# A change to a kernel

A Trainium2 kernel in raw Bass. Each change is traced through the code before it is run; then its result is given, and at the end why.

## The inputs

From the reference program:

~~~python
D_MODEL = 1024
BATCH = 1
SEQ = 1024
DEPTH = 1
N_HEADS = 8
HEAD_DIM = 64
ATT_WIDTH = N_HEADS * HEAD_DIM
PATTERNS = ((128, 1), (512, 4), (2048, 16))
SSM_GROUPS = 16
SSM_GROUP_CH = 16
SSM_WIDTH = SSM_GROUPS * SSM_GROUP_CH
SSM_STATE = 64
D_FF = 2048
CONV_W = 3
IN_WIDTH = 3 * ATT_WIDTH + SSM_WIDTH + 2 * D_MODEL
EPS = 1e-6
NEG_INF = -1e30
CHUNK = 128
A_GROUPS = 8
A_WIDTH = 512
A_HEAD = A_WIDTH // A_GROUPS
B_WIDTH = 512
CONV_WIDTH = 3
C_WIDTH = 512
POOL_WINDOWS = (2, 4, 8, 16)
C_GROUP = C_WIDTH // len(POOL_WINDOWS)
IN_TOTAL = 3 * A_WIDTH + 4 * B_WIDTH + 2 * C_WIDTH + 3 * D_MODEL
RMS_EPS = 1e-6
LN_EPS = 1e-5
_first_inputs = second_inputs
_narrow_inputs = second_inputs
_drawn_inputs = setup_inputs
def setup_inputs(seed=0):
    out = dict(first_inputs(seed))
    for name, value in second_inputs(seed + 1).items():
        if name != "x":
            out[name + "_2"] = value
    return out
def setup_inputs(seed=0):
    import zlib
    import numpy as np
    out = dict(_drawn_inputs(seed))
    spreads = {}
    factors = {'g_mix': 8.0,
     'b_gate': 8.0,
     'a_re': 64.0,
     'a_im': 46.8,
     'log_dt': 55.544,
     'b_re': 64.0,
     'b_im': 57.88,
     'c_re': 64.0,
     'c_im': 58.752,
     'b_glu': 8.0,
     'g_ffn': 5.034,
     'b_conv': 7.328}
    for name, (base, spread) in spreads.items():
        noise = np.random.default_rng([zlib.crc32(name.encode()), seed]).standard_normal(out[name].shape)
        drawn = base * np.exp(spread * noise) if base else spread * noise
        out[name] = __import__('jax').numpy.asarray(drawn.astype(out[name].dtype))
    for name, factor in factors.items():
        out[name] = (out[name] * factor).astype(out[name].dtype)
    return out
~~~

## The kernel

This version passes the check below. Parts that the changes do not touch are left out, as marked.

~~~python
from contextlib import ExitStack, contextmanager
import numpy as np
import concourse.bass as bass
from concourse import mybir
ACT = mybir.ActivationFunctionType
ALU = mybir.AluOpType
F32 = mybir.dt.float32
F32R = mybir.dt.float32r
P = 128
T = 1024
D = 1024
KD = D // P
HALF = 512
NB = 256
HEADS, HD = 8, 64
ATT = HEADS * HD
KA = ATT // P
# ... lines 18 to 28 left out
QB = T // P
# ... lines 30 to 34 left out
N_US, N_QKV, N_GATE, N_PROJ, N_OUT, N_FFN = 0, 1, 7, 15, 19, 23
# ... lines 36 to 52 left out
N_ADA_EARLY, N_ADA = 8, 24
SUMMED = 2
ADA_PARTS = ((0, 0, 4), (0, 4, 7), (0, 7, 8), (1, 0, 3), (1, 3, 8))
CONSTS = 7
ADA_DONE = 2
S5_PE = dict(cct_done=1, drive_done=2, taps_done=4, bu_ready=5, local_done=7, y_done=8, glu_done=10)
S5_DVE = dict(lrdt_ready=1, angle_ready=2, zeros_ready=3, krylov_ready=4, ct_ready=6, read_out_ready=7, bu_read=8, x_ready=10, y_read=11, y_gated=13, y_low=15)
S5_ACT = dict(dt_ready=1, turn_ready=3, drive_ready=4, taps_ready=6, yc_ready=7, y_active=9, sig_ready=11, y_high=13)
# ... lines 61 to 70 left out
    return sum(k in kinds for k in KIND[:n + 1])
# ... lines 72 to 77 left out
    at, out = 0, {}
# ... lines 79 to 82 left out
AHEAD = 3
# ... lines 84 to 90 left out
class Steps:
    def __init__(self, eng, sem):
        self.eng, self.sem, self.base, self.n = eng, sem, 0, 0
    def __call__(self, ins):
        ins.then_inc(self.sem, 1)
        self.n += 1
        self.eng.wait_ge(self.sem, self.base + self.n)
# ... lines 98 to 104 left out
        self.base, self.n = start + trips * per, 0
def constants():
# ... lines 107 to 112 left out
    slopes = np.float32(-8.0) * np.float32(2.0) ** -np.arange(1, HEADS + 1, dtype=np.float32)
    bias = np.float32(delta)[None] * slopes[:, None, None] + np.float32(log8)[None]
    inv = np.stack([1.0 / np.minimum(np.arange(1, 17), w) for w in WINDOWS])
    return dict(
        k_ident=np.eye(P, dtype=np.float32),
        k_bias=np.ascontiguousarray(bias, np.float32),
        k_inv=np.ascontiguousarray(np.broadcast_to(inv[None], (P, 4, 16)), np.float32),
    )
# ... lines 121 to 127 stand in the diff
        fence = ctx.enter_context(nc.sbuf_tensor("fence", [P, (nc.sbuf_top - base) // 4], F32))
        act_h = at("act_h", [P, KD, T], 0, F32R)
        act_l = at("act_l", [P, KD, T], 32 * kib, F32R)
        w_h = at("w_h", [P, 2, KD, NB], 64 * kib, F32R)
        w_l = at("w_l", [P, 2, KD, NB], 80 * kib, F32R)
# ... lines 133 to 142 left out
        ident = keep("ident", [P, P])
# ... lines 144 to 146 left out
        mod = keep("mod", [P, 48])
# ... lines 148 to 214 left out
        k_hh = at("k_hh", [P, 2, T], 104 * kib, F32R)
        k_ll = at("k_ll", [P, 2, T], 112 * kib, F32R)
        v_st = at("v_st", [P, 2, QB, P], 120 * kib)
# ... lines 218 to 233 stand in the diff
        o_h = at("o_h", [P, KA, T], 112 * kib, F32R)
# ... lines 235 to 245 stand in the diff
        w7_h = at("w7_h", [P, NPRE, KD // 2, P], 64 * kib, F32R)
        w7_l = at("w7_l", [P, NPRE, KD // 2, P], 80 * kib, F32R)
        sums_s = at("sum1", [P, KD // 2, P], 78 * kib), at("sum2", [P, KD // 2, P], 94 * kib)
        sums_f = at("sum1_f", [P, KD // 2, P], late), at("sum2_f", [P, KD // 2, P], late + 2 * kib)
        tsum = [at("tb12", [P, KD // 2, 4, HALF], 96 * kib, F32R), at("tb34", [P, KD // 2, 4, HALF], two, F32R)]
        tsum_f = [at("tb12_f", [P, KD // 2, 4, HALF], 96 * kib), at("tb34_f", [P, KD // 2, 4, HALF], two)]
# ... lines 252 to 254 left out
        r3 = at("r3", [P, 4, T], three)
        y_t = at("y_t", [P, KD, T], 160 * kib)
        o_row = at("o_row", [P, 2, D], 192 * kib)
# ... lines 258 to 271 stand in the diff
        op_d = nc.dram_tensor("operand_scratch", [3, 2, K2, P, T], F32).ap()
        sg_d = nc.dram_tensor("sg_scratch", [K2, P, T], F32).ap()
        h_d = nc.dram_tensor("h_scratch", [KD, P, T], F32).ap()
        h2_d = nc.dram_tensor("h2_scratch", [KD, P, T], F32).ap()
        f_d = nc.dram_tensor("f_scratch", [2, 2 * KD, P, T], F32).ap()
# ... lines 277 to 282 stand in the diff
        ys_d = nc.dram_tensor("ys_scratch", [2, P, T], F32).ap()
        taps_d = nc.dram_tensor("taps_scratch", [GROUPS, GCH, 2 * CHUNK - 1, GCH], F32).ap()
# ... lines 285 to 291 stand in the diff
            ln_var ln_std y_ready otr2 ostd orow
            prod_done sum_done w7_high w7_done p_copied q_done r_done c_done c11_act c11_dve g2_sig u_act z_act x_used
            op_high op_low t_sum t_high t_low hs_sq hs_used r1_done sig_used p_read x2_scaled""".split()
        s = {n: ctx.enter_context(nc.semaphore(n)) for n in names}
        def pair(name, n=2):
            return [ctx.enter_context(nc.semaphore(f"{name}{i}")) for i in range(n)]
        ada_in, w_in_, ws_in = pair("ada_in"), pair("w_in"), pair("ws_in")
        gate_out, gate_back = pair("gate_out"), pair("gate_back")
        qkv_out, head_in, bias_in, v_in = pair("qkv_out"), pair("head_in"), pair("bias_in"), pair("v_in")
        h_back, x2_back, row_out = pair("h_back"), pair("x2_back"), pair("row_out")
        x_in, dt_in = pair("x_in", QB // 2), ctx.enter_context(nc.semaphore("dt_in"))
# ... lines 303 to 310 left out
            return 16 + count
        def later(count):
# ... lines 313 to 318 stand in the diff
        assert n_a == P
        def col_a(name, j=0, n=1):
            return cols_a[:, at_a[name] + j:at_a[name] + j + n]
        def col_b(name, j=0, n=1):
            return cols_b[:, at_b[name] + j:at_b[name] + j + n]
        def weights(name, col, n=NB, row=0, k=KD):
            w = a[name][0]
            return w[row:row + k * P, :].rearrange("(k p) n -> p k n", p=P)[:, :, col]
        def slot(i):
            return ps[:, i, :]
# ... lines 329 to 381 left out
        def _(sp):
            sp.dma_start(ident[:], a["k_ident"]).then_inc(s["const_in"], 16)
# ... lines 384 to 394 left out
            def ada_part_in(i):
                h, lo, hi = ADA_PARTS[i]
# ... lines 397 to 399 left out
            def first(k, col):
                sp.dma_start(raw[:, k, :, :], weights("w_in", bass.ds(col, NB))).then_inc(w_in_[k], 16)
            def first_half_of(half, done):
                lo = half * KD // 2
# ... lines 404 to 476 left out
            def head(h):
                e, row = h % 2, slice(HD * (h % 2), HD * (h % 2) + HD)
                for half in range(2):
                    dst = slice(HD * half, HD * half + HD)
                    sp.dma_start(q2[dst, e, :].bitcast(F32), qk_d[h // 2, row, :]).then_inc(head_in[e], 16)
                    sp.dma_start(k_ll[dst, e, :].bitcast(F32), qk_d[KA + h // 2, row, :]).then_inc(head_in[e], 16)
            def head_bias(h):
                sp.dma_start(bias[:, h % 2, :], a["k_bias"][h]).then_inc(bias_in[h % 2], 16)
            def values_of(pair):
                sp.dma_start(v_st[:, pair % 2], v_d[:, :, P * pair:P * pair + P].rearrange("t p n -> p t n"))\
                  .then_inc(v_in[pair % 2], 16)
            def ada(b, half):
                sp.dma_start((ada_hi if half else ada_lo)[:],
                             weights("w_ada", bass.ds((N_ADA_EARLY + b) * NB, NB), row=half * D // 2, k=KD // 2))\
                  .then_inc(ada_in[half], 16)
            def proj(j):
# ... lines 493 to 495 left out
                sp.dma_start(raw[:, n % 2, 0:KA, :],
                             weights("w_proj_att", bass.ds(j * NB, NB), k=KA)).then_inc(w_in_[n % 2], 16)
                sp.dma_start(raw[:, n % 2, KA:KA + 2, :],
                             weights("w_proj_ssm", bass.ds(j * NB, NB), k=2)).then_inc(ws_in[n % 2], 16)
# ... lines 500 to 502 left out
            sp.wait_ge(qkv_out[0], 16 * (KA // 2 + 1))
# ... lines 504 to 511 left out
            for ch in range(2):
                sp.wait_ge(s["s5_act"], S5_ACT["y_high"] + ch)
# ... lines 514 to 518 left out
            for k in range(2):
                sp.wait_ge(qkv_out[k], 16 * (KA + 1))
# ... lines 521 to 524 left out
            for t in range(NT):
                k = t // 4 + 1
                if t % 4 == 1 and k < N_ADA - N_ADA_EARLY:
                    sp.wait_ge(s["ada_half"], k)
                    ada(k, 0)
                if t % 4 == 2 and k < N_ADA - N_ADA_EARLY:
                    sp.wait_ge(s["ada_summed"], SUMMED + k)
# ... lines 532 to 538 stand in the diff
                m = t // NH + 3
                if t % NH == 3:
                    if m < KD:
# ... lines 542 to 547 stand in the diff
                    sp.wait_ge(s["sm_ready"], AHEAD + NH * (h - 1))
                    head(h)
                    head_bias(h)
            sp.wait_ge(s["s_ready"], NT)
            sp.wait_ge(s["y_spill"], 64)
            for ch in range(2):
                sp.dma_start(ys_h[:, ch, :].bitcast(F32), ysh_d[ch]).then_inc(s["y_in"], 16)
                sp.dma_start(ys_l[:, ch, :].bitcast(F32), ysl_d[ch]).then_inc(s["y_in"], 16)
            def gates(j):
                for th in range(2):
                    sp.wait_ge(gate_out[th], AHEAD + 16 * (KD + 2 * j + 2))
                for cg in range(2):
# ... lines 560 to 567 stand in the diff
                gates(j)
                if j == 2:
                    load(N_OUT, 1, "w_out", 0)
            load(N_OUT + 1, 0, "w_out", NB)
            sp.wait_ge(s["h_out"], 16)
# ... lines 573 to 594 left out
            for n in range(NF):
# ... lines 596 to 599 left out
                if n == NF - 1:
                    sp.wait_ge(*beyond(f_out, 32 * (KD - 1)))
# ... lines 602 to 609 left out
            sp.wait_ge(*beyond(h2_out, 32))
# ... lines 611 to 620 left out
            sp.wait_ge(*beyond(f_out, 32 * KD))
# ... lines 622 to 635 left out
            sp.dma_start(ln_g[:], a["ln_g_2"].partition_broadcast(P).rearrange("p a n -> p (a n)")).then_inc(s["late_in"], 16)
            sp.dma_start(ln_b[:], a["ln_b_2"].partition_broadcast(P).rearrange("p a n -> p (a n)")).then_inc(s["late_in"], 16)
# ... lines 638 to 893 left out
        def _(pe):
# ... lines 895 to 907 left out
            def product(dst, k, cg, kc, high, low, kw=0, rest=None, each=None):
                for th in range(2):
                    last = product_half(dst, k, cg, kc, high, low, th, kw, None if th else rest, None if th else each)
                return last
            def product_pair(slots, k, kc, high, low, ready, base=0, split=None, head=None, within={}):
                for c in range(kc):
# ... lines 914 to 922 left out
                    else:
                        pe.wait_ge(ready, base + (c + 1))
# ... lines 925 to 964 left out
            def gate_part(i):
                g, part = i // 2, i % 2
                j, th = g // 2, g % 2
                n = N_GATE + j // 2
                if j % 2 == 0 and th == 0 and part == 0:
                    split_done(n)
                if part == 0:
                    pe.wait_ge(s["gate_read"], AHEAD + g)
# ... lines 973 to 979 stand in the diff
            def group_rows(g):
                return slice(NSTATE * (g % 2), NSTATE * (g % 2) + NSTATE)
            def s5_columns():
                for m in range(2):
                    for h in range(2):
                        last = nc.tensor.transpose(slot(3)[:, P * (2 * m + h):P * (2 * m + h) + P],
                                                   cc[:, m, h].rearrange("p a n -> p (a n)"), ident[:])
# ... lines 987 to 1003 left out
            def s5_in():
                pe.wait_ge(s["s5_act"], S5_ACT["drive_ready"] + 1)
# ... lines 1006 to 1031 left out
            pe.wait_ge(s["const_in"], 16)
            pe.wait_ge(c_in, 16)
            nc.tensor.transpose(slot(3)[:, 0:KD], c_row[:], ident[0:KD, 0:KD]).then_inc(s["colt"], 1)
            for t in range(QB):
                pe.wait_ge(x_in[t // 2], 16)
                if t == 3:
                    pe.wait_ge(s["c_ready"], 2)
# ... lines 1039 to 1052 left out
            def ada(dst, part):
                for cg in range(2):
                    last = nc.tensor.matmul(dst[:, cg:cg + 1], part[:, P * cg:P * cg + P], ones[:, 0:1], start=True, stop=True)
                return last
            ada_dst = ps[0:4, 2, 0:HALF]
            def ada_rows(i):
                h, lo, hi = ADA_PARTS[i]
# ... lines 1060 to 1063 left out
            def ada_scales(h, done):
                pe.wait_ge(s["ada_summed"], h + 1)
                nc.tensor.matmul(ada_dst, one_of[:, 0, :], ada_sum[:], start=False, stop=True, skip_group_check=True)\
                  .then_inc(done, 1)
            def ada_columns(h):
                pe.wait_ge(s["c_ready"], 3 + h)
# ... lines 1070 to 1072 left out
                last.then_inc(s["ada_done"], 1)
# ... lines 1074 to 1076 left out
            nc.tensor.transpose(slot(3)[:, P:P + n_b], rows[0:n_b, 1, :], ident[0:n_b, 0:n_b]).then_inc(s["colt"], 1)
# ... lines 1078 to 1083 left out
            pe.wait_ge(s["colt_read"], 1)
# ... lines 1085 to 1101 left out
            def glu():
                pe.wait_ge(s["s5_act"], S5_ACT["y_active"] + 1)
# ... lines 1104 to 1115 left out
            pe.wait_ge(s["qkv_read"], AHEAD + 6 * KA)
            def scores(t):
                h, qb = tiles[t]
# ... lines 1119 to 1121 left out
                if t >= 2:
                    pe.wait_ge(s["sm_ready"], AHEAD + t - 1)
                n = (qb + 1) * P
                for c0 in range(0, n, HALF):
                    w = min(HALF, max(2 * P, n - c0))
                    for k in (k_hh, k_ll):
                        last = nc.tensor.matmul(slot(t % 2)[:, c0:c0 + w], q2[:, e, P * qb:P * qb + P],
                                                k[:, e, c0:c0 + w], start=(k is k_hh), stop=(k is k_ll))
                last.then_inc(s["s_ready"], 1)
            def transposes(t):
# ... lines 1132 to 1204 stand in the diff
                split_done(N_PROJ + j)
                for cg in range(2):
# ... lines 1207 to 1216 stand in the diff
            split_done(N_OUT + 1)
            pe.wait_ge(s["proj_read"], AHEAD + KD)
            for cg in range(2):
                product(slot(2 + cg), 0, cg, KD, act_h, act_l).then_inc(s["gemm"], 1)
# ... lines 1221 to 1489 left out
        def _(act):
# ... lines 1491 to 1519 left out
            def norm_high(before, tok, buf, shift, after={}, first=None, place=None):
                for c in range(KD):
# ... lines 1522 to 1527 left out
                    A.activation(dst, src, ACT.Identity, bias=shift(c) if shift else 0.0).then_inc(s["hi_ready"], 1)
                    if c in after:
                        after[c]()
            def second_half_and_turns():
# ... lines 1532 to 1534 left out
                A.activation(turn[:, 1], prep[:, 2, :, :], ACT.Sin).then_inc(s["s5_act"], 1)
            act.wait_ge(s["mod_ready"], 1)
            act.wait_ge(s["head0"], 1)
            A.activation(act_h[:, 0, 0:HALF], nrm[:, 0, 0:HALF], ACT.Identity, bias=mod[:, 0:1]).then_inc(s["head0"], 1)
            norm_high(0, slice(0, T), lambda c: nrm[:, c % 2, :], lambda c: mod[:, c:c + 1], {3: second_half_and_turns},
                      first=slice(HALF, T))
            act.wait_ge(s["h_out"], 16)
            act.wait_ge(s["u_ready"], KD)
            for cg in range(2):
                act.wait_ge(s["gemm"], cg + 1)
                A.activation(us[:, cg, :].rearrange("p (t k) -> p k t", t=CHUNK),
                             slot(cg).rearrange("p (k t) -> p k t", t=CHUNK), ACT.Copy).then_inc(s["us_ready"], 1)
            def qkv(j):
# ... lines 1548 to 1550 left out
                for th in range(2):
# ... lines 1552 to 1556 left out
                    A.activation(qkv_st[:, k, tok], slot(0)[:, tok], ACT.Copy).then_inc(s["qkv_read"], 1)
# ... lines 1558 to 1564 left out
            def matrices():
                for i in range(2):
                    act.wait_ge(s["s5_pe"], S5_PE["drive_done"] + i)
                    A.activation(drive[:, 4 * i:4 * i + 4].rearrange("p j m n -> p (j m n)"), slot(1 + i), ACT.Copy)\
                     .then_inc(s["s5_act"], 1)
                act.wait_ge(s["s5_pe"], S5_PE["taps_done"])
                A.activation(taps_s[:].rearrange("p (j g) c -> p g j c", g=2),
                             slot(3).rearrange("p (g j c) -> p g j c", g=2, c=GCH)[:, :, 0:STILES, :], ACT.Copy)\
                 .then_inc(s["s5_act"], 1)
            def chunks_out():
                for i in range(2):
                    act.wait_ge(s["s5_pe"], S5_PE["y_done"] + i)
                    A.activation(y_c[:].rearrange("p (j g) k -> p g j k", g=2)[:, i],
                                 slot(1 + i).rearrange("p (j k) -> p j k", j=STILES), ACT.Copy)\
                     .then_inc(s["s5_act"], 1)
            def gelu():
                for ch in range(2):
                    act.wait_ge(s["s5_dve"], S5_DVE["y_read"] + ch)
                    A.activation(yg[:, ch, :], yg[:, ch, :], ACT.Gelu_apprx_tanh).then_inc(s["s5_act"], 1)
            def glu():
                for o in range(2):
                    act.wait_ge(s["s5_pe"], S5_PE["glu_done"] + o)
                    A.activation(sig[:, o, :], slot(2 + o), ACT.Sigmoid, bias=col_a("b_glu", o)).then_inc(s["s5_act"], 1)
            def y_high():
                act.wait_ge(s["s5_dve"], S5_DVE["y_gated"] + 1)
                for o in range(2):
                    A.activation(ysh_st[:, o, :].rearrange("p (k t) -> p k t", t=CHUNK),
                                 yg[:, o, :].rearrange("p (t k) -> p k t", t=CHUNK), ACT.Copy).then_inc(s["s5_act"], 1)
            behind = {1: matrices, 5: chunks_out, 7: gelu, 8: glu, 9: y_high}
            for j in range(3 * KA):
                qkv(j)
# ... lines 1596 to 1616 stand in the diff
            def gate_logits(g):
                j, th = g // 2, g % 2
                if g >= 2:
                    act.wait_ge(gate_out[g % 2], AHEAD + 16 * (g // 2))
                if th:
# ... lines 1622 to 1636 stand in the diff
            for t in range(NT):
                if t + 1 < NT:
                    transposed(t + 1)
                if t % 2 == 0 and t < NT - 2:
                    gate_logits(t // 2)
                if t + 2 < NT:
# ... lines 1643 to 1658 stand in the diff
                act.wait_ge(s["mix_ready"], c + 1)
                A.activation(act_h[:, c, :], mix[:, 0, :], ACT.Copy).then_inc(s["mh_ready"], 1)
# ... lines 1661 to 1689 left out
            def weights_high(i, o):
# ... lines 1691 to 1704 left out
                A.activation(w7_h[:, SLOTS[o]], src, ACT.Copy).then_inc(s["w7_high"], 1)
            def part(n, i, func, sem, dst=None):
# ... lines 1707 to 1719 left out
            def copies(n, o):
                if o == 0:
# ... lines 1722 to 1724 left out
                    A.activation(quad(n, 0), bank_of(n, "a"), ACT.Copy).then_inc(s["p_copied"], 1)
                else:
                    act.wait_ge(s["prod_done"], NPRE * n + 3)
                    A.activation(quad(n, 3), bank_of(n, "e"), ACT.Copy).then_inc(s["p_copied"], 1)
# ... lines 1729 to 1922 left out
        def _(dve):
# ... lines 1924 to 1930 left out
            v.tensor_copy(cols_b[:, 0:n_b], slot(3)[:, P:P + n_b]).then_inc(s["colt_read"], 1)
            dve.wait_ge(s["colt_read"], 1)
            def modulation(lo, hi, src):
                return v.tensor_tensor(mod[:, lo:hi], src, col_a("b_ada", lo, hi - lo), ALU.add)
# ... lines 1935 to 1941 left out
            def ada_early(i):
                h, lo, hi = ADA_PARTS[i]
# ... lines 1944 to 1989 left out
            def norm(before, tok, buf, g, shift, rstd, after={}, first=None, head=None, early=None):
                def part(c, x):
# ... lines 1992 to 2157 left out
            for o in range(2):
                dve.wait_ge(s["s5_act"], S5_ACT["sig_ready"] + 1)
                v.tensor_tensor(yg[:, o, :], yg[:, o, :], sig[:, o, :], ALU.mult).then_inc(s["s5_dve"], 1)
            def smallest(t):
                h, qb = tiles[t]
                n = (qb + 1) * P
# ... lines 2164 to 2174 stand in the diff
                                       op0=ALU.add, op1=ALU.min,
                                       accum_out=neg_max[:, t % 4:t % 4 + 1]).then_inc(s["sm_ready"], 1)
# ... lines 2177 to 2198 stand in the diff
                        dve.wait_ge(ada_in[c // (KD // 2)], 16 * (k + 1))
                    if c == 0:
                        if k >= 2:
                            dve.wait_ge(s["ada_done"], ADA_DONE + k - 1)
                        step(v.tensor_scalar(part, w, c_act[:, 0:1], None, ALU.mult))
                        continue
                    ins = v.scalar_tensor_tensor(part, w, c_act[:, c:c + 1], part, ALU.mult, ALU.add)
# ... lines 2206 to 2208 left out
                    elif c == KD - 1:
                        ins.then_inc(s["ada_summed"], 1)
                    else:
                        step(ins)
            for o in range(2):
                dve.wait_ge(s["s5_act"], S5_ACT["y_high"] + o)
                v.tensor_tensor(ysl_st[:, o, :].rearrange("p (k t) -> p k t", t=CHUNK),
# ... lines 2216 to 2224 stand in the diff
            near_half(0)
# ... lines 2226 to 2242 stand in the diff
            v.scalar_tensor_tensor(gain[:, 1], mod[:, 4 * KD:5 * KD], 1.0, col_a("g_ffn", 0, KD), ALU.add, ALU.mult)\
             .then_inc(s["mod_ready"], 1)
            with step.loop(2, 4) as i:
                for b in range(2):
                    for cg in range(2):
# ... lines 2248 to 2255 stand in the diff
                        dve.wait_ge(s["mh_ready"], 4 * i + c + 1)
                        v.tensor_tensor(act_l[:, bass.ds(4 * i + c, 1), :].rearrange("p a n -> p (a n)"), mix[:, 0, :],
                                        act_h[:, bass.ds(4 * i + c, 1), :].rearrange("p a n -> p (a n)").bitcast(F32),
                                        ALU.subtract).then_inc(s["merged_ready"], 1)
# ... lines 2260 to 2301 left out
            def token_sums(phase, b):
                first, x11, x12, x21, x22 = tsum_f[1], *(tsum_f[0][:, b, i, :] for i in range(4))
# ... lines 2304 to 2306 left out
                else:
                    dve.wait_ge(*beyond(h2_out, 32))
# ... lines 2309 to 2312 left out
                for j, i in enumerate(T_ORDER):
                    dve.wait_ge(s["t_high"], 16 * phase + 4 * b + j + 1)
                    v.tensor_tensor(tsum[i // 2][:, b, 2 * (i % 2) + 1, :], tsum_f[i // 2][:, b, 2 * (i % 2) + 1, :],
                                    tsum[i // 2][:, b, 2 * (i % 2), :].bitcast(F32), ALU.subtract).then_inc(s["t_low"], 1)
# ... lines 2317 to 2706 left out
~~~

## The check

Each version is built for the chip and then run in the instruction-level simulator with its race detector on. The run must end, and the outputs must be finite and agree with the reference within bounds. A version can fail by a data race, a semaphore race, a deadlock, NaN or inf, wrong values, a read of memory that it has not written, or a refusal by the build. The simulator fills memory that was never written with NaN and refuses most reads of bytes that still belong to an earlier tile.

## Change 1, to the kernel above

~~~diff
--- before.py
+++ after.py
@@ -121,7 +121,7 @@
 def build(nc, a, out):
     ctx = ExitStack()
     with ctx:
-        base = -(-nc.sbuf_base // 32) * 32
+        base = -(-nc.sbuf_base // 512) * 512
         kib = 1024
         def at(name, shape, offset, dt=F32):
             return nc.alloc_sbuf_tensor_at(name, shape, dt, offset=base + offset)
@@ -218,16 +218,15 @@
         bias = at("bias", [P, 2, T], 146 * kib + 512)
         ada_lo = at("ada_lo", [P, KD // 2, NB], 154 * kib + 512)
         ada_hi = at("ada_hi", [P, KD // 2, NB], 200 * kib)
-        prob_long = at("prob_long", [P, 2, T], 160 * kib)
-        prob_short = at("prob_short", [P, 2, HALF], 168 * kib)
-        pt_long = at("pt_long", [P, T], 172 * kib)
-        pt_short = at("pt_short", [P, HALF], 176 * kib)
-        gate_st = at("gate_st", [P, 2, HALF], 178 * kib)
-        ada_part = at("ada_part", [P, 2, NB], 182 * kib)
-        o_tok = at("o_tok", [P, QB, ATT], 184 * kib)
-        neg_max = at("neg_max", [P, 4], 204 * kib)
-        den = at("den", [P, 4], 204 * kib + 32)
-        rden = at("rden", [P, 4], 204 * kib + 64)
+        ada_parts = at("ada_part0", [P, NB], 158 * kib + 512), at("ada_part1", [P, NB], 206 * kib)
+        prob = at("prob", [P, 3, T], 160 * kib)
+        prob_t = at("prob_t", [P, 2, T], 172 * kib)
+        gate_st = at("gate_st", [P, 2, HALF], 180 * kib)
+        o_raw = at("o_raw", [P, KA, T], 184 * kib)
+        over_den = at("over_den", [P, HALF], 204 * kib)
+        neg_max = at("neg_max", [P, 4], 207 * kib)
+        den = at("den", [P, 2, QB], 207 * kib + 32)
+        rden = at("rden", [P, 2, QB // 2], 207 * kib + 96)
         sig = at("sig", [P, 2, T], 176 * kib)
         ysh_st = at("ysh_st", [P, 2, T], 168 * kib, F32R)
         ysl_st = at("ysl_st", [P, 2, T], 176 * kib, F32R)
@@ -235,11 +234,11 @@
         o_l = at("o_l", [P, KA, T], 160 * kib, F32R)
         ys_h = at("ys_h", [P, 2, T], 96 * kib, F32R)
         ys_l = at("ys_l", [P, 2, T], 104 * kib, F32R)
-        gate_in = at("gate_in", [P, 2, 2, T], 184 * kib)
+        gate_in = at("gate_in0", [P, 2, T], 146 * kib + 512), at("gate_in1", [P, 2, T], 184 * kib)
         mix = at("mix", [P, 2, T], 176 * kib)
         conv = at("conv", [P, 2, T], 192 * kib)
         ffn = at("ffn", [P, T], 200 * kib)
-        two, three = 160 * kib - 160, 192 * kib - 160
+        two, three = 159 * kib, 191 * kib
         assert spot[0] <= two, spot[0] / kib
         vg = at("vg", [P, QB, W2], three)
         merged = at("merged", [P, KD, T], two)
@@ -258,14 +257,24 @@
         g_row = at("g_row", [P, D], 200 * kib)
         o_sq = at("o_sq", [P, LAST_C * P], 96 * kib)
         o_ssq = at("o_ssq", [P, 5, QB], 104 * kib)
-        tiles = [(h, qb) for h in range(HEADS) for long in range(QB - 1, QB // 2 - 1, -1) for qb in (long, QB - 1 - long)]
+        tiles = [(h, qb) for h in range(HEADS) for qb in range(QB - 1, -1, -1)]
         NT = len(tiles)
         NH = QB
         STAGED = 5
         def prob_of(t):
-            return (prob_short if t % 2 else prob_long)[:, t // 2 % 2, :]
+            return prob[:, (t + 2) % 3, :]
         def prob_t_of(t):
-            return pt_short if t % 2 else pt_long
+            return prob_t[:, t % 2, :]
+        def is_long(t):
+            return tiles[t][1] >= 4
+        def longs(t):
+            return sum(is_long(i) for i in range(t + 1))
+        def shorts(t):
+            return t + 1 - longs(t)
+        def head_rows(h):
+            return slice(HD * (h % 2), HD * (h % 2) + HD)
+        def token_half(i):
+            return slice(0, HALF) if i % 2 else slice(HALF, T)
         ps = ctx.enter_context(nc.psum_tensor("ps", [P, 4, T], F32))
         gates_d = nc.dram_tensor("gates_scratch", [2 * KD, P, T], F32).ap()
         gates2_d = nc.dram_tensor("gates2_scratch", [3 * KD, P, T], F32).ap()
@@ -277,6 +286,7 @@
         x2_d = nc.dram_tensor("x2_scratch", [KD, P, T], F32).ap()
         qk_d = nc.dram_tensor("qk_scratch", [2 * KA, P, T], F32).ap()
         v_d = nc.dram_tensor("v_scratch", [QB, P, ATT], F32).ap()
+        rden_d = nc.dram_tensor("rden_scratch", [2 * HEADS, HALF], F32).ap()
         ysh_d = nc.dram_tensor("ysh_scratch", [2, P, T], F32).ap()
         ysl_d = nc.dram_tensor("ysl_scratch", [2, P, T], F32).ap()
         us_d = nc.dram_tensor("us_scratch", [2, P, T], F32).ap()
@@ -285,7 +295,7 @@
         names = """vec_in const_in late_in g_row_in dve act colt colt_read c_ready consts_ready tr
             h_ready h_out ada_done mod_ready mod_read sq_ready sq_used std_ready rstd_ready t_ready hi_ready
             u_ready w_high w_half w_split gemm us_ready gate_read s5_pe s5_dve s5_act s5_store u_in s5_load qkv_read staged s_ready sm_ready
-            p_ready pt0 pt1 ptc0 ptc1 pv o_ready otr oh_ready ot_ready proj_read mix_ready mh_ready
+            p_ready pt0 pt1 ptc0 ptc1 pv o_ready oh_ready ot_ready proj_read mix_ready mh_ready
             merged_ready out_read acc_ready silu_ready a_read v_read fh_ready f_ready down_read
             sums_ready ada_summed ada_half first_half gate_sig y_spill y_in head0 ptshort diag_ready wst_done wst_ready wst_masked v2_read vn_ready sg_done sg_read
             pooled pool_done cp_ready mc_ready m2_high m2_ready s5_in mod2_ready passed
@@ -313,6 +323,7 @@
             return 32 + count
         def beyond(sem, count):
             return sem[0], sem[1] + count
+        rden_out, rden_in, rden_ready, o_norm = (s["const_in"], 16), (s["h_out"], 16), (s["colt_read"], 1), (s["c_ready"], 4)
         op_ready = (op_in, later(64)), beyond(f_in[0], 64 + 32 + 32), (op_in, later(64 + 32))
         at_a, n_a = places(ROWS_A)
         at_b, n_b = places(ROWS_B)
@@ -532,7 +543,7 @@
                     ada(k, 1)
                 if t in (NT // 4 + 1, NT // 2 + 1):
                     pair = t // (2 * NH) + 1
-                    sp.wait_ge(s["pv"], AHEAD + 2 * NH * (pair - 1))
+                    sp.wait_ge(s["pv"], AHEAD + NH * (pair - 1))
                     for k in range(2):
                         sp.wait_ge(qkv_out[k], 16 * (KA + 2))
                     values_of(pair)
@@ -542,6 +553,15 @@
                         load_gate(m)
                     else:
                         proj(m - KD)
+                if t % 4 == 2:
+                    sp.wait_ge(*beyond(rden_ready, t // 4 + 1))
+                    sp.dma_start(rden_d[t // 4].rearrange("(b p) -> p b", p=P), rden[:, t // 4 % 2, :]).then_inc(rden_out[0], 16)
+                if t % 4 == 3:
+                    i = t // 4
+                    sp.wait_ge(*beyond(rden_out, 16 * (i + 1)))
+                    if i:
+                        sp.wait_ge(*beyond(o_norm, i))
+                    sp.dma_start(over_den[head_rows(i // 2), :], rden_d[i].partition_broadcast(HD)).then_inc(rden_in[0], 16)
                 h = t // NH + 2
                 if t % NH == 5 and h < HEADS:
                     sp.wait_ge(s["s_ready"], NH * (h - 1))
@@ -560,8 +580,9 @@
                     if j:
                         sp.wait_ge(s["proj_read"], AHEAD + 2 * j + cg - 1)
                     for g in range(2):
-                        sp.dma_start(gate_in[:, cg, g, :], gates_d[g * KD + 2 * j + cg]).then_inc(gate_back[cg], 16)
-            sp.wait_ge(s["otr"], KA)
+                        sp.dma_start(gate_in[cg][:, g, :], gates_d[g * KD + 2 * j + cg]).then_inc(gate_back[cg], 16)
+            sp.wait_ge(s["sm_ready"], AHEAD + NT)
+            sp.wait_ge(s["ot_ready"], 2)
             gates(0)
             proj(3)
             for j in range(1, 4):
@@ -973,7 +994,7 @@
                 tok = slice(HALF * th, HALF * th + HALF)
                 for c in range(KD // 2 * part, KD // 2 * part + KD // 2):
                     for p, (w, x) in enumerate(((w_h, act_h), (w_h, act_l), (w_l, act_h))):
-                        last = nc.tensor.matmul(slot(1)[:, HALF:T], w[:, n % 2, c, P * (j % 2):P * (j % 2) + P], x[:, c, tok],
+                        last = nc.tensor.matmul(slot(3)[:, HALF:T], w[:, n % 2, c, P * (j % 2):P * (j % 2) + P], x[:, c, tok],
                                                 start=(c == 0 and p == 0), stop=(c == KD - 1 and p == 2))
                 if part:
                     last.then_inc(s["gemm"] if th else s["first_half"], 1)
@@ -1132,73 +1153,62 @@
                 qb = tiles[t][1]
                 src = prob_of(t)
                 pe.wait_ge(s["p_ready"], t + 1)
-                if t % 2:
-                    pe.wait_ge(s["ptc0"], t // 2 + 1)
-                elif t:
-                    pe.wait_ge(s["ptshort"], t // 2)
+                if t:
+                    pe.wait_ge(*((s["ptc0"], longs(t - 1)) if is_long(t - 1) else (s["ptshort"], shorts(t - 1))))
                 for b in range(min(4, qb + 1)):
                     last = nc.tensor.transpose(slot(2)[:, P * b:P * b + P], src[:, P * b:P * b + P], ident[:])
                 last.then_inc(s["pt0"], 1)
                 if qb >= 4:
                     if t:
-                        pe.wait_ge(s["ptc1"], t // 2)
+                        pe.wait_ge(s["ptc1"], longs(t) - 1)
                     for b in range(4, qb + 1):
                         last = nc.tensor.transpose(slot(2)[:, P * b:P * b + P], src[:, P * b:P * b + P], ident[:])
                     last.then_inc(s["pt1"], 1)
-            def values(t):
-                h, qb = tiles[t]
+            def values(u):
+                t = 2 * u + 1
+                h = tiles[t][0]
                 pair = h // 2
-                if qb >= 4:
-                    pe.wait_ge(s["ptc0"], t // 2 + 1)
-                    pe.wait_ge(s["ptc1"], t // 2 + 1)
+                if is_long(t):
+                    pe.wait_ge(s["ptc0"], longs(t))
+                    pe.wait_ge(s["ptc1"], longs(t))
                 else:
-                    pe.wait_ge(s["ptshort"], t // 2 + 1)
-                if t % (2 * NH) == 0:
+                    pe.wait_ge(s["ptshort"], shorts(t))
+                if t // (2 * NH) != (t - 2) // (2 * NH):
                     pe.wait_ge(v_in[pair % 2], 16 * (pair // 2 + 1))
-                if t >= 2:
-                    pe.wait_ge(s["o_ready"], AHEAD + t - 1)
-                dst = slot(3)[:, HALF * (t % 2):HALF * (t % 2) + HALF]
-                src = prob_t_of(t)
-                for b in range(qb + 1):
-                    last = nc.tensor.matmul(dst[:, 0:HD], src[:, P * b:P * b + P],
-                                            v_st[:, pair % 2, b, HD * (h % 2):HD * (h % 2) + HD],
-                                            start=(b == 0), stop=(b == qb))
+                if u >= 2:
+                    pe.wait_ge(s["o_ready"], AHEAD + 2 * (u - 1))
+                cols = slice(P * (u % 2), P * (u % 2) + P)
+                for b in range(tiles[2 * u][1] + 1):
+                    for i in range(2):
+                        if b <= tiles[2 * u + i][1]:
+                            last = nc.tensor.matmul(slot(3)[HD * i:HD * i + HD, cols],
+                                                    v_st[:, pair % 2, b, head_rows(h)], prob_t_of(2 * u + i)[:, P * b:P * b + P],
+                                                    start=(b == 0), stop=(b == tiles[2 * u + i][1]))
                 last.then_inc(s["pv"], 1)
-                if t % 4 == 3:
-                    k = t // 4
+                if u % 2:
+                    k = u // 2
                     pe.wait_ge(s["ada_summed"], SUMMED + k + 1)
-                    ada(dst[:, HD:HD + 2], ada_part[:, k % 2]).then_inc(s["ada_done"], 1)
+                    if k:
+                        pe.wait_ge(s["mod2_ready"], k)
+                    ada(slot(3)[:, 2 * P:2 * P + 2], ada_parts[k % 2]).then_inc(s["ada_done"], 1)
             for t in range(2):
                 scores(t)
+            pe.wait_ge(s["s5_act"], S5_ACT["sig_ready"] + 1)
             gate_part(0)
             scores(2)
             pe.wait_ge(s["s5_dve"], S5_DVE["y_gated"] + 1)
             transposes(0)
-            def out_transposes(c, dst):
-                for t in range(QB):
-                    last = nc.tensor.transpose(dst[:, P * t:P * t + P], o_tok[:, t, P * c:P * c + P], ident[:])
-                last.then_inc(s["otr"], 1)
             for t in range(NT):
                 if t + 3 < NT:
                     scores(t + 3)
                 if t + 1 < NT - 2:
                     gate_part(t + 1)
+                if t >= NT - 2:
+                    gate_part(t)
+                if t % 2:
+                    values(t // 2)
                 if t + 1 < NT:
                     transposes(t + 1)
-                if t == NT - 3:
-                    pe.wait_ge(s["sm_ready"], AHEAD + NT - 1)
-                    pe.wait_ge(s["o_ready"], AHEAD + 2 * NH)
-                    out_transposes(0, slot(0))
-                if t == NT - 2:
-                    gate_part(NT - 2)
-                values(t)
-            pe.wait_ge(s["ptshort"], NT // 2)
-            out_transposes(1, slot(2))
-            gate_part(NT - 1)
-            pe.wait_ge(s["o_ready"], AHEAD + NT)
-            out_transposes(2, slot(3))
-            pe.wait_ge(s["ot_ready"], 2)
-            out_transposes(3, slot(2))
             pe.wait_ge(s["y_in"], 64)
             pe.wait_ge(s["gate_read"], AHEAD + 4 * KD)
             for j in range(KA):
@@ -1207,10 +1217,13 @@
                     if j:
                         pe.wait_ge(s["proj_read"], AHEAD + 2 * j + cg - 1)
                     elif cg:
-                        pe.wait_ge(s["ot_ready"], KA)
-                    product(slot(2 * cg + 1), (N_PROJ + j) % 2, cg, 2, ys_h, ys_l, kw=KA).then_inc(s["gemm"], 1)
-                    first = s["ot_ready"] if j == 0 and cg == 0 else None
-                    product(slot(2 * cg), (N_PROJ + j) % 2, cg, KA, o_h, o_l, each=first).then_inc(s["gemm"], 1)
+                        pe.wait_ge(s["o_ready"], AHEAD + NT)
+                    product(slot(2 * cg + 1), (N_PROJ + j) % 2, cg, 2, ys_h, ys_l, kw=KA)
+                    if j:
+                        product(slot(2 * cg), (N_PROJ + j) % 2, cg, KA, o_h, o_l).then_inc(s["gemm"], 2)
+                if j == 0:
+                    for cg in range(2):
+                        product(slot(2 * cg), N_PROJ % 2, cg, KA, o_h, o_l, each=None if cg else s["ot_ready"]).then_inc(s["gemm"], 2)
             pe.wait_ge(s["proj_read"], AHEAD + KD - 1)
             split_done(N_OUT)
             product_pair((0, 1), 1, KD, act_h, act_l, s["merged_ready"])
@@ -1596,21 +1609,22 @@
                 if j in behind:
                     behind[j]()
             def softmax(t):
-                n = (tiles[t][1] + 1) * P
+                h, qb = tiles[t]
+                n = (qb + 1) * P
                 act.wait_ge(s["sm_ready"], AHEAD + t + 1)
-                if t >= 4:
-                    act.wait_ge(s["o_ready"], AHEAD + t - 3)
+                if t >= 2 * NH:
+                    act.wait_ge(*beyond(rden_ready, t // 4 - 3))
                 A.activation(prob_of(t)[:, 0:n], prob_of(t)[:, 0:n], ACT.Exp, scale=-1.0,
-                             bias=neg_max[:, t % 4:t % 4 + 1], accum_out=den[:, t % 4:t % 4 + 1])\
+                             bias=neg_max[:, t % 4:t % 4 + 1], accum_out=den[:, h % 2, qb:qb + 1])\
                  .then_inc(s["p_ready"], 1)
             def transposed(t):
                 qb = tiles[t][1]
                 if qb >= 4:
-                    act.wait_ge(s["pt1"], t // 2 + 1)
+                    act.wait_ge(s["pt1"], longs(t))
                 else:
                     act.wait_ge(s["pt0"], AHEAD + t + 1)
                 if t >= 2:
-                    act.wait_ge(s["pv"], AHEAD + t - 1)
+                    act.wait_ge(s["pv"], AHEAD + t // 2)
                 keys = slice(HALF if qb >= 4 else 0, (qb + 1) * P)
                 A.activation(prob_t_of(t)[:, keys], slot(2)[:, keys], ACT.Copy)\
                  .then_inc(s["ptc1"] if qb >= 4 else s["ptshort"], 1)
@@ -1622,15 +1636,17 @@
                     act.wait_ge(s["gemm"], units_before(N_GATE) + j + 1)
                 else:
                     act.wait_ge(s["first_half"], HALF_GATE + j + 1)
-                A.activation(gate_st[:, g % 2, :], slot(1)[:, HALF:T], ACT.Identity, bias=col_a("b_gate", j))\
+                A.activation(gate_st[:, g % 2, :], slot(3)[:, HALF:T], ACT.Identity, bias=col_a("b_gate", j))\
                  .then_inc(s["gate_read"], 1)
             def gate_store(g):
                 j, th = g // 2, g % 2
                 act.wait_ge(s["gate_read"], AHEAD + g + 1)
                 act.dma_start(gates_d[j, :, HALF * th:HALF * th + HALF], gate_st[:, g % 2, :]).then_inc(gate_out[g % 2], 16)
-            def o_high(c, src):
-                act.wait_ge(s["otr"], c + 1)
-                A.activation(o_h[:, c, :], src, ACT.Copy).then_inc(s["oh_ready"], 1)
+            def o_high(c):
+                act.wait_ge(*beyond(o_norm, 4 * c + 4))
+                if c < 2:
+                    act.wait_ge(s["s_ready"], NT)
+                A.activation(o_h[:, c, :], o_raw[:, c, :], ACT.Copy).then_inc(s["oh_ready"], 1)
             softmax(0)
             softmax(1)
             transposed(0)
@@ -1643,16 +1659,14 @@
                     softmax(t + 2)
                 if t % 2 and t < NT - 2:
                     gate_store(t // 2)
-                if t == NT - 3:
-                    o_high(0, slot(0))
-            o_high(1, slot(2))
+                if t >= NT - 3:
+                    o_high(t - (NT - 3))
             gate_logits(NT // 2 - 1)
             gate_store(NT // 2 - 1)
-            o_high(2, slot(3))
-            o_high(3, slot(2))
+            o_high(3)
             def gate_sigmoid(c):
                 act.wait_ge(gate_back[c % 2], 32 * (c // 2 + 1))
-                A.activation(gate_in[:, c % 2], gate_in[:, c % 2], ACT.Sigmoid).then_inc(s["gate_sig"], 1)
+                A.activation(gate_in[c % 2][:], gate_in[c % 2][:], ACT.Sigmoid).then_inc(s["gate_sig"], 1)
             for c in range(2):
                 gate_sigmoid(c)
             for c in range(KD):
@@ -2164,11 +2178,8 @@
                 dve.wait_ge(s["s_ready"], t + 1)
                 if t % NH == 0:
                     dve.wait_ge(bias_in[h % 2], 16 * (h // 2 + 1))
-                if t >= 4:
-                    if t % 2:
-                        dve.wait_ge(s["pt0"], AHEAD + t - 3)
-                    else:
-                        dve.wait_ge(s["pt1"], (t - 4) // 2 + 1)
+                if t >= 3:
+                    dve.wait_ge(*((s["pt1"], longs(t - 3)) if is_long(t - 3) else (s["pt0"], AHEAD + t - 2)))
                 dve.sem_inc(s["passed"], 1)
                 v.tensor_tensor_reduce(out=prob_of(t)[:, 0:n], in0=slot(t % 2)[:, 0:n],
                                        in1=bias[:, h % 2, T - n:T], scale=-0.125, scalar=3e38,
@@ -2177,22 +2188,34 @@
             def near_half(t):
                 dve.wait_ge(s["pt0"], AHEAD + t + 1)
                 if t >= 2:
-                    dve.wait_ge(s["pv"], AHEAD + t - 1)
-                v.tensor_copy(pt_long[:, 0:HALF], slot(2)[:, 0:HALF]).then_inc(s["ptc0"], 1)
-            def normalised(t):
-                h, qb = tiles[t]
-                dve.wait_ge(s["pv"], AHEAD + t + 1)
-                step(v.reciprocal(rden[:, t % 4:t % 4 + 1], den[:, t % 4:t % 4 + 1]))
-                src = slot(3)[:, HALF * (t % 2):HALF * (t % 2) + HALF]
-                if t % 4 == 3:
-                    lo = 2 * N_ADA_EARLY + 2 * (t // 4)
-                    dve.wait_ge(s["ada_done"], ADA_DONE + t // 4 + 1)
-                    v.tensor_tensor(mod[:, lo:lo + 2], src[:, HD:HD + 2], col_a("b_ada", lo, 2), ALU.add)\
+                    dve.wait_ge(s["pv"], AHEAD + t // 2)
+                v.tensor_copy(prob_t_of(t)[:, 0:HALF], slot(2)[:, 0:HALF]).then_inc(s["ptc0"], 1)
+            def read_values(u):
+                h = tiles[2 * u][0]
+                dve.wait_ge(s["pv"], AHEAD + u + 1)
+                for i in range(2):
+                    qb = tiles[2 * u + i][1]
+                    v.tensor_copy(o_raw[head_rows(h), h // 2, P * qb:P * qb + P],
+                                  slot(3)[HD * i:HD * i + HD, P * (u % 2):P * (u % 2) + P]).then_inc(s["o_ready"], 1)
+                if u % 2:
+                    lo = 2 * N_ADA_EARLY + 2 * (u // 2)
+                    dve.wait_ge(s["ada_done"], ADA_DONE + u // 2 + 1)
+                    v.tensor_tensor(mod[:, lo:lo + 2], slot(3)[:, 2 * P:2 * P + 2], col_a("b_ada", lo, 2), ALU.add)\
                      .then_inc(s["mod2_ready"], 1)
-                v.tensor_scalar(o_tok[:, qb, HD * h:HD * h + HD], src[:, 0:HD],
-                                rden[:, t % 4:t % 4 + 1], None, ALU.mult).then_inc(s["o_ready"], 1)
+            def over_denominators(i):
+                h, lo = i // 2, 0 if i % 2 else QB // 2
+                dve.wait_ge(s["p_ready"], 4 * i + 4)
+                if i >= 2:
+                    dve.wait_ge(*beyond(rden_out, 16 * (i - 1)))
+                v.reciprocal(rden[:, i % 2, :], den[:, h % 2, lo:lo + QB // 2]).then_inc(rden_ready[0], 1)
+            def normalised(i):
+                h = i // 2
+                x = o_raw[head_rows(h), h // 2, token_half(i)]
+                dve.wait_ge(*beyond(rden_in, 16 * (i + 1)))
+                dve.wait_ge(s["o_ready"], AHEAD + 4 * i + 4)
+                v.tensor_tensor(x, x, over_den[head_rows(h), :], ALU.mult).then_inc(o_norm[0], 1)
             def ada_chunks(k, chunks):
-                part = ada_part[:, k % 2]
+                part = ada_parts[k % 2][:]
                 for c in chunks:
                     w = (ada_hi if c >= KD // 2 else ada_lo)[:, c % (KD // 2), :]
                     if c % (KD // 2) == 0:
@@ -2216,9 +2239,11 @@
                                 yg[:, o, :].rearrange("p (t k) -> p k t", t=CHUNK),
                                 ysh_st[:, o, :].bitcast(F32).rearrange("p (k t) -> p k t", t=CHUNK), ALU.subtract)\
                  .then_inc(s["s5_dve"], 1)
-            def o_low(c, src):
+            def o_low(c):
                 dve.wait_ge(s["oh_ready"], c + 1)
-                v.tensor_tensor(o_l[:, c, :], src, o_h[:, c, :].bitcast(F32), ALU.subtract).then_inc(s["ot_ready"], 1)
+                if c < 3:
+                    dve.wait_ge(s["pt0"], AHEAD + NT - 2 + c)
+                v.tensor_tensor(o_l[:, c, :], o_raw[:, c, :], o_h[:, c, :].bitcast(F32), ALU.subtract).then_inc(s["ot_ready"], 1)
             dve.wait_ge(s["y_spill"], 64)
             for t in range(3):
                 smallest(t)
@@ -2226,17 +2251,22 @@
             for k in range(2):
                 dve.wait_ge(qkv_out[k], 16 * (KA + 2))
             for t in range(NT):
-                if t % 2 and t + 1 < NT:
-                    near_half(t + 1)
                 if t + 3 < NT:
                     smallest(t + 3)
                 ada_chunks(t // 4, ((0, 1, 2), (3, 4, 5), (6, 7), ())[t % 4])
-                normalised(t)
-                if t == NT - 3:
-                    o_low(0, slot(0))
-            o_low(1, slot(2))
-            o_low(2, slot(3))
-            o_low(3, slot(2))
+                if t % 4 == 2:
+                    over_denominators(t // 4)
+                if t % 2:
+                    read_values(t // 2)
+                if t + 1 < NT and is_long(t + 1):
+                    near_half(t + 1)
+                if t % 4 == 1 and t >= 4:
+                    normalised(t // 4 - 1)
+                if t >= NT - 2:
+                    o_low(t - (NT - 2))
+            normalised(NT // 4 - 1)
+            for c in range(2, KA):
+                o_low(c)
             for k in range(2):
                 dve.wait_ge(gate_out[k], AHEAD + 16 * 2 * KD)
             dve.wait_ge(s["mod2_ready"], 16)
@@ -2248,8 +2278,8 @@
                         c = 2 * b + cg
                         dve.wait_ge(s["gate_sig"], 4 * i + c + 1)
                         dve.wait_ge(s["gemm"], 8 * i + units_before(N_PROJ) + 4 * b + 2 * cg + 2)
-                        step(v.tensor_tensor(mix[:, 0, :], slot(2 * cg), gate_in[:, cg, 0, :], ALU.mult))
-                        v.tensor_tensor(mix[:, 1, :], slot(2 * cg + 1), gate_in[:, cg, 1, :], ALU.mult)\
+                        step(v.tensor_tensor(mix[:, 0, :], slot(2 * cg), gate_in[cg][:, 0, :], ALU.mult))
+                        v.tensor_tensor(mix[:, 1, :], slot(2 * cg + 1), gate_in[cg][:, 1, :], ALU.mult)\
                          .then_inc(s["proj_read"], 1)
                         dve.wait_ge(s["proj_read"], AHEAD + 4 * i + c + 1)
                         v.tensor_tensor(mix[:, 0, :], mix[:, 0, :], mix[:, 1, :], ALU.add).then_inc(s["mix_ready"], 1)
~~~

### Trace

1. Hunks in order.
- Base is rounded to 512.
- Attention buffers are relaid: `prob` 160-172 KiB, `prob_t` 172-180, `gate_st` 180-184, `o_raw` 184-200, `over_den` 204-206, `ada_parts` at 158.5 and 206, and `neg_max`/`den`/`rden` from 207.
- `gate_in` is split (146.5 and 184); `two` and `three` drop to 159 and 191.
- Tiles run qb 7..0 per head, with counts from `longs` and `shorts`.
- `rden_d` and four reused semaphores appear.
- SP gains a store and a broadcast load per four tiles, and new waits before `gates(0)`.
- Gate logits move to `slot(3)[:, HALF:T]`.
- `values(u)` computes two tiles transposed in `slot(3)[:, 0:256]`, with ada in columns 256-257.
- The output transposes go; the projection is reordered with increments of 2.
- ACT and DVE bodies change to match.

2. Space. `rden` ends at 207 KiB + 128 B. The old `r3` ended at 208 KiB - 160 B above a base rounded to 32. Rounding to 512 adds at most 480 B, so `rden` ends at most 207 KiB + 608 B above the old base, against the old 207 KiB + 864 B. It fits. `spot[0] <= two` depends on omitted lines.

3. Probability buffers. `smallest(t)` reuses tile t-3's buffer. For t=3 it waits `pt1 >= longs(0)=1`; for t=7, tile 4 is short and the wait is `pt0 >= AHEAD+5`, exactly tile 4; for t=63, `pt0 >= AHEAD+61`. `prob_t` of tile t reuses that of t-2, read by `values(t//2-1)`, which is pv count t//2, the count waited for. Closed.

4. Transpose banks. `transposes(8)` follows short tile 7: `ptshort >= shorts(7)=4`, and bank 5 needs `ptc1 >= longs(8)-1=4`. Both match the readers.

5. Does the loop deadlock? DVE iteration 2 waits `p_ready >= 4`, which needs softmax(3). ACT issues that in iteration 1 after transposed(2), which waits pv 1 from values(0) in PE iteration 1. That needs near_half(1), issued by DVE in iteration 0. For the last trip, SP at t=62 needs reciprocal 15 (DVE t=62); SP at t=63 needs `o_norm` 15, from `normalised(14)` at DVE t=61; `normalised(15)` follows the loop. No cycle.

6. Denominators. i=0 covers qb 7..4, `lo=4`, token half HALF..T; i=1 covers qb 3..0, `lo=0`. `(b p) -> p b` gives token b*128+p, in agreement. `den` reuse at t=16 waits `rden_ready` 1 and at t=20 waits 2. Each DMA on `rden_out` is waited for before the next is issued, so the completion counts cannot mix. The bases 16, 16, 1, 4 match the printed uses; `op_in` and its companions are defined in omitted lines.

7. Final operands. `o_l` chunks 0, 1, 2 overwrite prob indices 0, 1, 2, last used by tiles 61, 62, 63; the `pt0` thresholds AHEAD+62, +63, +64 match. `o_h` 0 and 1 cover `k_ll`, guarded by `s_ready` NT; 2 and 3 cover `v_st`, guarded through o_norm and pv. `gate_in[0]` covers `bias`, guarded by `sm_ready` AHEAD+64; `gate_in[1]` covers `o_raw` 0 and 1, guarded by `ot_ready` 2.

8. Matmul legality. `v_st` [128,64] is stationary and `prob_t` [128,128] is moving, giving d by queries. Outputs start at partitions 0 or 64. The two interleaved groups occupy different quadrants, and the Trainium skill's PSUM page says `first_mm` clears only the quadrants written. Values are correct.

9. Gate bank 7. `gate_part(0)` waits `sig_ready+1`, so the sigmoid's read of slot 3 has ended. Each next group waits `gate_read`. Closed.

10. Bank 6 while in flight. PE increments pv on the last value matmul and then, for odd u, issues ada into columns 256-257 of the same bank. DVE `read_values(u)` waits only for pv before both `tensor_copy` reads; `ada_done` is waited for afterwards. The old code waited for `ada_done` before reading `src` on such tiles. What holds ada back? Only `ada_summed` (k+1 at DVE iteration 4k+2) and `mod2_ready` k (iteration 4k-1), both earlier than this read. Nothing orders u=1's ada write against u=1's copies. The PSUM page names a TensorE write and a VectorE read of one bank and quadrant as a collision even at disjoint columns.

11. The next pair: u=2, PE iteration 5. `values(2)` waits `o_ready >= AHEAD+2`, i.e. `read_values(0)`. Does another wait cover `read_values(1)` (DVE iteration 3)? `scores(8)` waits `sm_ready` AHEAD+7, from `smallest(6)`, issued earlier in that same DVE iteration. Tile 5 is short, so the wait is `ptshort` from ACT, whose inputs trace to DVE iteration 2. No cover. For long tiles `ptc0` does cover it: near_half(2u+1) follows `read_values(u-1)` on DVE. So a short pair such as u=2 leaves bank 6 written in columns 0-127 while columns 128-255 may be read.

12. The last trip, by bytes. `read_values(31)` makes two copies (`o_ready` reaches AHEAD+64), waits for `ada_done`, then reads `slot(3)[:, 2 * P:2 * P + 2]`. PE, after ada, waits `y_in` 64 (needs `s_ready` and `y_spill`), `gate_read` AHEAD+32 (ACT, whose last DVE input is `o_norm` 12), and the weight split. Then for j=0, cg=1 it waits `pe.wait_ge(s["o_ready"], AHEAD + NT)` and runs `product(slot(3), ...)`, whose first half writes columns 0-511. The wait covers the two copies, not the modulation read behind them. The replaced wait, `ot_ready` KA, stood after every DVE read. `split_done` is in omitted lines; no printed line ties it to `mod2_ready` 16. Columns 256-257 therefore have an unordered DVE read and PE write.

13. Later projection counts: for j=0 both cg products add 2 each, total 4; for j=1, 2 per cg. DVE's first wait asks for base+2 and cg=1 asks for base+4. Consistent with the old totals.

14. Ranking. First met are the bank 6 conflicts: at u=1 ada against the copies, then `values(2)` against `read_values(1)`. The byte-level overlap at the end (step 12) stands independently of how banks are tracked. Whether they coincide in time depends on the schedule, but no semaphore orders them. No deadlock or wrong index was found. The forecast is a data race in PSUM slot 3.

Verdict before the run: it fails with a data race (chance of passing: 20 in 100).

### Result

The version was refused by the build.

~~~text
ValueError: Your last dimension for rden_scratch ap.ap=[[1, 128], [128, 4]] isn't contiguous! This results in O(n) DMAs for 1 element each. Fix or silence with `dma_start(..., allow_slow_non_contiguous=True)` or `with nc.allow_non_contiguous_dma(reason=...)`, which add [1, 1] padding
  line 2735, in kernel: build(nc, aps, out)
  line 392, in build: @block.sync
  line 558, in _: sp.dma_start(rden_d[t // 4].rearrange("(b p) -> p b", p=P), rden[:, t // 4 % 2, :]).then_inc(rden_out[0], 16)
~~~

## Trying a fix

The message names the DRAM side of the store at line 558 of `build`. `rden_d[t // 4].rearrange("(b p) -> p b", p=P)` views 512 floats as [step, count] pairs [1, 128] and [128, 4], so its last dimension steps 128 elements and each descriptor would carry one float. The change added this store; step 6 checked its token order, not its contiguity. Storing `(p b)` gives [4, 128], [1, 4]: each partition writes its four adjacent reciprocals as one run. DRAM element 4p+b then holds token 128b+p, so a reader must restore the order. Doing that in the broadcast load would give its source a last step of 4, the same slip. The load therefore stays contiguous, and `normalised` reads `over_den` through a `d b p` view, matched by a `d b p` view of `o_raw`.

~~~diff
--- before.py
+++ after.py
@@ -556,5 +556,5 @@
                 if t % 4 == 2:
                     sp.wait_ge(*beyond(rden_ready, t // 4 + 1))
-                    sp.dma_start(rden_d[t // 4].rearrange("(b p) -> p b", p=P), rden[:, t // 4 % 2, :]).then_inc(rden_out[0], 16)
+                    sp.dma_start(rden_d[t // 4].rearrange("(p b) -> p b", p=P), rden[:, t // 4 % 2, :]).then_inc(rden_out[0], 16)
                 if t % 4 == 3:
                     i = t // 4
@@ -2211,8 +2211,8 @@
             def normalised(i):
                 h = i // 2
-                x = o_raw[head_rows(h), h // 2, token_half(i)]
+                x = o_raw[head_rows(h), h // 2, token_half(i)].rearrange("d (b p) -> d b p", p=P)
                 dve.wait_ge(*beyond(rden_in, 16 * (i + 1)))
                 dve.wait_ge(s["o_ready"], AHEAD + 4 * i + 4)
-                v.tensor_tensor(x, x, over_den[head_rows(h), :], ALU.mult).then_inc(o_norm[0], 1)
+                v.tensor_tensor(x, x, over_den[head_rows(h), :].rearrange("d (p b) -> d b p", p=P), ALU.mult).then_inc(o_norm[0], 1)
             def ada_chunks(k, chunks):
                 part = ada_parts[k % 2][:]
~~~

Both DRAM accesses now end in a contiguous dimension, and output element 128b+p meets reciprocal 4p+b, so the values hold. Space, counts and waits are unchanged. The refusal came before any simulation, so the PSUM conflicts of steps 10 to 12 may show next: ada or `values` writing bank 6 beside the copies, or the last modulation read against the projection. Their weight depends on how banks are tracked and on left-out waits, which keeps the chance below even. Chance of passing: 42 in 100.

The patched version failed with a data race.

~~~text
PsumBankConflict: PSUM bank conflict (core 0): DVE READ(ps) and the earlier PE WRITE(ps) both use PSUM bank 6, partitions 0-31, and nothing orders them: the earlier instruction is PE instruction #1239 and engine DVE is only synchronized with PE instructions through #1237. Two engines may not access one 2048-byte PSUM bank within the same 32-partition quadrant at the same time, reads included and whether or not their bytes overlap (here partitions 0-127 on PE and 0-63 on DVE): the bank is one single-ported RAM per partition and the hardware does not arbitrate. On trn2 the NEFF runs to completion and NRT reports TRAINIUM_NC_ERROR_TYPE_PSUM_COLLISION (NRT_EXEC_COMPLETED_WITH_ERR, code 1004), a colliding read can return corrupted data and a colliding Activation or DVE write is mostly dropped; measured for every pairing of a PE write, an Activation read or write and a DVE read or write in one block, clean across quadrants and across banks. Order the two with a semaphore wait, or put them on different banks. (neuron-cc's scheduler fences such pairs, in a pass concourse does not run; Tile s
~~~

### A second try, on top of the first

The refusal of the first try is gone, its cause right; a race it hid now shows, the one of step 10. For u=1 DVE holds only pv, which matches "through #1237" if #1237 is the last value matmul; #1239 is then likely the second `ada` matmul, on partitions 0-127, while the copy reads 0-63 of bank 6. The change moved the `ada_done` wait behind the copies. Waiting and reading the modulation first restores the old order, and the last copy's `o_ready` then also follows that read, which closes step 12. Step 11 needs more: `values(u)` counts only `read_values(u - 2)`, so short pairs write the bank during `read_values(u - 1)`. One bank allows no overlap, so the wait must be AHEAD + 2u from u=1. The message is cut at its end.

~~~diff
--- before.py
+++ after.py
@@ -1176,6 +1176,6 @@
                 if t // (2 * NH) != (t - 2) // (2 * NH):
                     pe.wait_ge(v_in[pair % 2], 16 * (pair // 2 + 1))
-                if u >= 2:
-                    pe.wait_ge(s["o_ready"], AHEAD + 2 * (u - 1))
+                if u:
+                    pe.wait_ge(s["o_ready"], AHEAD + 2 * u)
                 cols = slice(P * (u % 2), P * (u % 2) + P)
                 for b in range(tiles[2 * u][1] + 1):
@@ -2194,8 +2194,4 @@
                 h = tiles[2 * u][0]
                 dve.wait_ge(s["pv"], AHEAD + u + 1)
-                for i in range(2):
-                    qb = tiles[2 * u + i][1]
-                    v.tensor_copy(o_raw[head_rows(h), h // 2, P * qb:P * qb + P],
-                                  slot(3)[HD * i:HD * i + HD, P * (u % 2):P * (u % 2) + P]).then_inc(s["o_ready"], 1)
                 if u % 2:
                     lo = 2 * N_ADA_EARLY + 2 * (u // 2)
@@ -2203,4 +2199,8 @@
                     v.tensor_tensor(mod[:, lo:lo + 2], slot(3)[:, 2 * P:2 * P + 2], col_a("b_ada", lo, 2), ALU.add)\
                      .then_inc(s["mod2_ready"], 1)
+                for i in range(2):
+                    qb = tiles[2 * u + i][1]
+                    v.tensor_copy(o_raw[head_rows(h), h // 2, P * qb:P * qb + P],
+                                  slot(3)[HD * i:HD * i + HD, P * (u % 2):P * (u % 2) + P]).then_inc(s["o_ready"], 1)
             def over_denominators(i):
                 h, lo = i // 2, 0 if i % 2 else QB // 2
~~~

Bank 6 now alternates strictly: value matmuls, `ada` on odd u, all DVE reads, next matmuls. No cycle arises: `values(u)` in PE trip 2u+1 needs DVE trip 2u-1, and `ada` needs sums from DVE trip 4k+2, before the read in trip 4k+3. The final product into slot 3 now follows the modulation read. The risk left is another hidden fault, in a reused semaphore, a tight SBUF overlay or a left-out wait. Chance of passing: 70 in 100.

The patched version passed the check.

The run confirms both patches together, in the simulator and not on a chip. It does not test the step 11 and step 12 orders alone. The patch cures the faults and keeps the relayout. It gives up the overlap of a short pair's value matmuls with the previous pair's copies, and the copies of odd u now wait for `ada`. The `mod2_ready` wait in `values` is now redundant, and so are the alternating columns.

## Why change 1 failed

The rule that refused the build is the builder's own: in a raw Bass kernel like this one, a DMA view whose last dimension has a step above 1 is refused unless the call or an enclosing context opts in. The Trainium skill's DMA page supports the cost: a strided last dimension lowers to one descriptor per element. Nothing protected these lines before the change, because the reciprocals never left SBUF. They were per-partition scalars over queries, and the transposed output made them a row that needed a trip through DRAM.

The second fault falls under the rule of the skill's PSUM page. Two engines must not access one bank and quadrant at once, whichever bytes they use, and the chip does not arbitrate. Before the change each tile of a pair had its own bank of slot 3. The modulation read came after `ada_done` and before the multiply that increments `o_ready`, so that count covered every read of the bank. The change put both pairs' columns and the `ada` columns into one bank but kept a wait two units back, tiles before and pairs now, which suits two banks.

The trace in hindsight. Step 6 stopped short. Its token order for `(b p) -> p b` is right, but it never asked whether the builder accepts that pattern in a DMA. Step 8 tested operand legality for the matmuls only; no step did so for the new DMA.

Step 7 omitted chunk 3 of `o_l`, which covers `prob_t` index 0. It closes: `normalised(NT // 4 - 1)` waits `o_ready` AHEAD + 64 before `o_low(3)`.

Step 14 and the verdict forecast a data race as the failure; the build refused the version first. With the store mended, the first try's run met the bank 6 conflict of step 10, so that step holds. Steps 11 and 12 name orders that no run tested alone. By the printed waits step 11 holds, and step 12 holds as far as the left-out `split_done` allows. The patched version closes both: `values(u)` waits `o_ready` AHEAD + 2 * u, and the modulation read precedes the copies that raise that count.

To carry over. When a change adds a DMA through a rearranged DRAM view, write out both sides' [step, count] pairs. In a raw Bass kernel like this one, if the last dimension has a step above 1 and neither the call nor an enclosing `nc.allow_non_contiguous_dma` opts in to slow non-contiguous transfers, expect the build to refuse it before any race can be seen. A race found by the same trace still stands behind the refusal: mend both.
